# A change to a kernel

A Trainium2 kernel in raw Bass. Each change is traced through the code before it is run; then its result is given, and at the end why.

## The inputs

From the reference program:

~~~python
D_MODEL = 1024
BATCH = 1
SEQ = 1024
DEPTH = 1
DEC_BATCH = 8
DEC_SEQ = 1
PAST_LEN = 2048
PAGE_SIZE = 128
H_A = 4
HD_A = 64
G_B = 4
CHUNK_B = 128
W_B = 256
H_C = 4
HD_C = 64
DILATED_PAIRS = ((128, 1), (512, 4), (2048, 16))
WINDOW_C = 2048
N_BUCKETS = 32
MAX_DIST = 2048
POOL_WINDOWS = (2, 4, 8, 16)
G_D = 4
C_D = 64
POOL_BUF = 15
N_BRANCH = 4
MIX_W = 256
Q_BLOCK = 128
D_IN = 3 * H_A * HD_A + H_A + 2 * W_B + 3 * H_C * HD_C + G_D * C_D
N_EXPERTS = 16
N_GROUPS = 4
TOP_K = 2
D_EXPERT = 256
ALPHA = (2 * DEPTH) ** 0.25
BETA = (8 * DEPTH) ** -0.25
LN_EPS = 1e-5
NEG_INF = -1e30
kernel_name = 'hybrid_fox_gmlp_dilated_pool_moe_step'
~~~

The reference program's inputs, by name, type and shape:

~~~text
x_prompt: float32 [1, 1024, 1024]
x_sample: float32 [8, 1, 1024]
cache_k_a: float32 [1, 160, 128, 4, 64]
cache_v_a: float32 [1, 160, 128, 4, 64]
cache_logf_a: float32 [1, 160, 128, 4]
state_k_c: float32 [1, 8, 2048, 4, 64]
state_v_c: float32 [1, 8, 2048, 4, 64]
state_pool_d: float32 [1, 8, 15, 256]
page_table: int32 [8, 16]
w_in: float32 [1, 1024, 2308]
b_forget: float32 [1, 4]
sgu_ln_g: float32 [1, 256]
sgu_ln_b: float32 [1, 256]
w_spatial: float32 [1, 4, 128, 128]
b_spatial: float32 [1, 4, 128]
t5_table: float32 [32, 4]
w_pool: float32 [1, 4, 64, 64]
pool_scale: float32 [1, 256]
w_gate: float32 [1, 1024, 4096]
b_gate: float32 [1, 4, 1024]
w_branch: float32 [1, 4, 256, 1024]
w_out: float32 [1, 1024, 1024]
ln1_g: float32 [1, 1024]
ln1_b: float32 [1, 1024]
w_router: float32 [1024, 16]
b_router: float32 [16]
w1: float32 [1, 16, 1024, 256]
w3: float32 [1, 16, 1024, 256]
w2: float32 [1, 16, 256, 1024]
ln2_g: float32 [1, 1024]
ln2_b: float32 [1, 1024]
~~~

## The kernel

This version passes the check below. Parts that the changes do not touch are left out, as marked.

~~~python
import math
from contextlib import ExitStack
import numpy as np
import concourse.bass as bass
from concourse import mybir
F32 = mybir.dt.float32
F32R = mybir.dt.float32r
BF16 = mybir.dt.bfloat16
U16 = mybir.dt.uint16
I32 = mybir.dt.int32
U32 = mybir.dt.uint32
ALU = mybir.AluOpType
ACT = mybir.ActivationFunctionType
AX = mybir.AxisListType
P = 128
D = 1024
KD = D // P
SEQ = 1024
NT = SEQ // P
NB = 8
TOK = SEQ + NB
CH = TOK // 3
# ... lines 23 to 26 left out
W = 256
# ... lines 28 to 30 left out
ALPHA = 2.0 ** 0.25
# ... lines 32 to 37 left out
OVER = (2 * TOK - 2) // P
SLOTS = (NE + OVER) * P
TBW = SEQ + P
# ... lines 41 to 43 left out
TILE_ORDER = (8, 0, 1, 2, 3, 4, 5, 6, 7)
RORDER = (8, 0, 1, 2, 3, 4, 5, 6, 7)
VFA_ORDER = (2, 3, 4, 5, 6, 7, 0, 1)
PROJECTED = ([("uv", t) for t in TILE_ORDER] + [("vfa", NT)] + [("vfa", t) for t in VFA_ORDER[:2]] + [("qka", NT)]
             + [("vfa", t) for t in VFA_ORDER[2:]]
             + [("qka", t) for t in TILE_ORDER[1:]] + [("qkc", NT), ("vpd", NT)]
             + [(c, t) for c in ("qkc", "vpd") for t in TILE_ORDER[1:]])
MERGED = (1, 3, 2, 0)
OUT_SLOT = {1: 0, 3: 1, 2: 2, 0: 3}
SC = {"qka": 0, "vfa": 512, "qkc": 772, "vpd": 1284}
SW = 1796
def rows(t):
    return P if t < NT else NB
def build(nc, a):
    ctx = ExitStack()
    with ctx:
        names = [0]
        BASE = 16512
        def at(off, shape, dt=F32):
            names[0] += 1
            return ctx.enter_context(placed(nc, f"b{names[0]}_{off}", shape, dt, BASE + off))
        sems = {}
# ... lines 66 to 72 stand in the diff
            "ys2": ("kdma0", 192), "ys3": ("kdma1", 256),
            "os": ("softplus", 2), "x2": ("v_done", 1), "vo": ("lpre", 1), "heads": ("ltot", 1),
        }
        def S(name):
            name = GOES_ON.get(name, (name, 0))[0]
            if name not in sems:
                sems[name] = ctx.enter_context(nc.semaphore(name))
            return sems[name]
        def N(name, count):
            return GOES_ON.get(name, (name, 0))[1] + count
        TOKB = KD * TOK * 4
        XT, OT, MT, RING = 0, TOKB, 2 * TOKB, 3 * TOKB
        RINGB = TOKB + 8192
        QK = RING + RINGB
        VR = QK + 16384
        PD = VR + 8192
        BI = PD + 8192
        TMP = BI + 16384
        xT = at(XT, [P, KD, TOK])
        oT = at(OT, [P, 4, 2, TOK])
        mT = at(MT, [P, KD, TOK])
        w_ring = at(RING, [P, 2, KD, 512])
        uv = at(QK, [P, NT + 1, 512])
        qT = at(QK, [P, 2, SEQ])
        kT = at(QK + 8192, [P, 2, SEQ])
        va = at(VR, [P, NT, W])
        vp = at(VR, [P, NT, 512])
        fb = at(BI, [P, H, SEQ])
        tb = at(BI, [P, H, SEQ])
# ... lines 102 to 161 left out
        OB = TOKB // 4
# ... lines 163 to 169 left out
        halves = [at(PSB, [P, SEQ]), at(PSB + 4096, [P, SEQ])]
        pbuf = [halves + [at(OT + 2 * (TOKB // 4) + o, [P, SEQ]) for o in (0, 4096)],
                halves + [at(MT, [P, SEQ]), at(MT + 4096, [P, SEQ])]]
# ... lines 173 to 181 left out
        dT = at(RING, [P, 2, TOK])
        sd = at(PSB + 7168, [P, W])
        spool = at(RING + 16384, [P, 16, W])
        ps = ctx.enter_context(nc.psum_tensor("ps", [P, 8, 512], F32))
# ... lines 186 to 222 left out
        xH, xL = at(RING, [P, KD, TOK], F32R), at(XT, [P, KD, TOK], F32R)
        oH, oL = at(QK, [P, 4, 2, TOK], F32R), at(OT, [P, 4, 2, TOK], F32R)
# ... lines 225 to 229 left out
        WORDER = RORDER
# ... lines 231 to 233 left out
        wo_lo = [at(OT + OB, [P, KD, 512], F32R), at(XT, [P, KD, 512], F32R)]
        wo_hi = [at(QK, [P, KD, 512], F32R), at(XT + 16384, [P, KD, 512], F32R)]
        mL = at(MT, [P, KD, TOK], F32R)
        mring = at(QK + 16384, [P, 3, KD, P], F32R)
# ... lines 238 to 244 left out
        xin = at(OT + 3 * OB, [P, 2, D])
# ... lines 246 to 278 left out
        for nm, shape, dt in (("before", [P, P], F32), ("ones2", [P, P], F32), ("valid", [P, 9], F32), ("tileno", [P, OVER], F32),
                              ("brow", [P, 16], F32), ("first", [P, 16], F32), ("base", [P, 16], F32), ("token", [P, 9], F32)):
# ... lines 281 to 325 left out
            return [p for p in range(max(0, last - 3), last + 1)]
        assert sorted(QUEUE) == list(range(NE + OVER))
        def emit_sp2(sp):
            def merge_weights(first, last):
                with sp.Fori(first // 2, last // 2) as i:
                    for u in range(2):
                        w0 = sp.snap(i * 2 + (1 + u), min_val=1, max_val=4 * KD)
                        src = a["w_merge"][bass.ds(i * 2 + u, 1)].rearrange("a p n -> (a p) n")
                        sp.wait_ge(S("merge_free"), w0)
                        sp.dma_start(wg[:, u, :], src).then_inc(S(f"wg{u}"), 16)
            merge_weights(0, 26)
            sp.wait_ge(S("mb"), 72)
            sp.wait_ge(S("heads"), N("heads", 2 * NB))
            for k in range(2):
                sp.dma_start(wo_raw[0][:, 4 * k:4 * k + 4, :], a["w_out"][:, 4 * k:4 * k + 4, 0:512]).then_inc(S("wo0"), 16)
            sp.dma_start(wr[:], a["w_router"]).then_inc(S("wo"), 16)
            sp.dma_start(ln1[0][:], a["ln1_g"].to_broadcast([P, D])).then_inc(S("wo"), 16)
            sp.dma_start(ln1[1][:], a["ln1_b"].to_broadcast([P, D])).then_inc(S("wo"), 16)
            merge_weights(26, 32)
            for nm in ("before", "valid", "tileno", "first", "base", "token"):
                sp.dma_start(rt[nm][:], a[nm]).then_inc(S("rc"), 16)
            sp.dma_start(rt["brow"][:], a["b_router"].to_broadcast([P, NE])).then_inc(S("rc"), 16)
# ... lines 348 to 354 stand in the diff
            for k in range(2):
                sp.dma_start(wo_raw[1][:, 4 * k:4 * k + 4, :], a["w_out"][:, 4 * k:4 * k + 4, 512:D]).then_inc(S(f"wo1_{k}"), 16)
            xs = a["xs"].rearrange("(t p) c -> t p c", p=P)
            used = {}
            def slots_of(q):
                if QUEUE[q] < NE:
                    return xs[QUEUE[q]]
                t = sp.snap(used[q] * QUEUE[q], min_val=0, max_val=NE + OVER - 1)
                return xs[bass.ds(t, 1)].rearrange("o p c -> (o p) c")
            def expert(q):
                if QUEUE[q] < NE:
                    return a["w13"][QUEUE[q]], a["w2"][QUEUE[q]]
                j = QUEUE[q] - NE
                e = sp.value_load(rt["tei"][0:1, j:j + 1], min_val=0, max_val=NE - 1)
                return (a["w13"][bass.ds(e, 1)].rearrange("a p n -> (a p) n"),
                        a["w2"][bass.ds(e, 1)].rearrange("a p n -> (a p) n"))
            def load_w13(m, src):
                half = m % 2
                sp.dma_start(w13_raw[m % 4][:].rearrange("p k n -> p (k n)"), src[:, half * 2048:(half + 1) * 2048],
                             cond=used.get(m // 2)).then_inc(S(f"w13_{m % 4}"), 16)
            def load_w2(q, src):
# ... lines 376 to 384 left out
            def store_x1(s):
                t = WORDER[s]
# ... lines 387 to 397 left out
            sp.wait_ge(S("y1"), NT + 1)
# ... lines 399 to 417 left out
            for q in range(NQ):
# ... lines 419 to 424 left out
                if q + 2 < NQ:
                    sp.wait_ge(S("w2l"), N("w2l", q + 1))
# ... lines 427 to 435 left out
            for s in range(NT + 1):
                t = WORDER[s]
                r = rows(t)
                sp.dma_start(acc[0:r, s, 0:D], a["yd"][t * P:t * P + r, :]).then_inc(S(f"yg{s}"), 16)
            for s in range(NT + 1):
                t = WORDER[s]
# ... lines 442 to 450 left out
        def emit_pe2(pe, mm, tr):
            def mm3(out, hi, lo, mhi, mlo, start, stop):
                mm(out, hi, mhi, start=start, stop=False)
                mm(out, hi, mlo, start=False, stop=False)
                return mm(out, lo, mhi, start=False, stop=stop)
# ... lines 456 to 462 left out
            def spread(n):
                pe.wait_ge(S("dmc"), n)
                mm(ps[:, 4, P:P + 32], mcol[0:32, 0:1].to_broadcast([32, P]), ident[0:32, 0:32],
                   start=True, stop=True).then_inc(S("dmb"), 1)
            def total(n):
                pe.wait_ge(S("dsum"), n)
                mm(ps[:, 4, 2 * P:2 * P + 32], one[:, 0:1].to_broadcast([P, P]), dsum[:], start=True, stop=True).then_inc(S("dtot"), 1)
            def values_of_c(b):
# ... lines 471 to 474 left out
                for r in range(4):
                    w = (b * 4 + r) * H
                    m = mm(ps[32 * r:32 * r + 32, 5 + b % 2, 0:W], pC[:, w:w + 32], vc[b % 2][:, r, :] if r < 3 else v_new[:, b % 2, :],
                           start=True, stop=True)
                m.then_inc(S("dv"), 1)
            def values_a(s):
# ... lines 481 to 486 left out
                for r in range(8 + half):
                    a_, g = half * 8 + r, r % 4
                    w = (b * 17 + a_) * H
                    m = mm(ps[32 * g:32 * g + 32, 5 + b % 2, 0:W], pA[:, w:w + 32], value_tiles[s % 4][:, r, :] if r < 8 else v_new[:, b % 2, :],
                           start=(a_ < 4), stop=(a_ >= 13))
                m.then_inc(S("dv"), 1)
            def heads_out(first, b):
# ... lines 494 to 496 left out
                for f in range(2):
                    m = mm(ps[:, 7, 384 + 2 * (NB * f + b):386 + 2 * (NB * f + b)], vo[:, f * P:(f + 1) * P], sel[:, 2 * f:2 * f + 2],
# ... lines 499 to 516 left out
            pe.wait_ge(S("x2"), N("x2", 2 * KD))
            for j in range(4 * KD):
                n, ch, u = j // KD, j % KD, j % 2
                branch, slot = MERGED[n], OUT_SLOT[MERGED[n]]
                pe.wait_ge(S("wsplit"), 2 * j + 2)
                hi, lo = wH[u], wL[:, u, :]
                for c in range(3):
                    q = 3 * j + c
                    s = ((u + c) % 2) * 2
                    tk = slice(c * CH, (c + 1) * CH)
                    pe.wait_ge(S("mp"), q + 1)
                    for k in range(KD):
                        w = slice(k * P, (k + 1) * P)
                        m = mm3(ps[:, s, 0:CH], hi[:, w], lo[:, w], xH[:, k, tk], xL[:, k, tk], k == 0, k == KD - 1)
                    m.then_inc(S("mg"), 1)
                    if ch == 0 and c == 0:
                        pe.wait_ge(S("os"), N("os", (1, 2, 4, 6)[n]))
                    for f in range(2):
                        w = slice(D + f * P, D + (f + 1) * P)
                        m = mm3(ps[:, s + 1, 0:CH], hi[:, w], lo[:, w], oH[:, slot, f, tk], oL[:, branch, f, tk], f == 0, f == 1)
                    m.then_inc(S("mb"), 1)
                    decode(q)
# ... lines 539 to 562 stand in the diff
                r = rows(WORDER[s])
                pe.wait_ge(S("x1"), s + 1)
                if s == 0:
                    pe.wait_ge(S("wo"), 48)
                else:
                    pe.wait_ge(S("x1T"), s)
                for k in range(KD):
                    m = tr(ps[:, 4 + k // 4, (k % 4) * P:(k % 4) * P + r], acc[0:r, s, k * P:(k + 1) * P], r)
                m.then_inc(S("x1tr"), 1)
            def part_logits(s):
                r = rows(WORDER[s])
                pe.wait_ge(S("x1T"), s + 1)
                if s == BATCHES[2][0]:
                    pe.wait_ge(S("near"), 1)
                elif s == BATCHES[3][0]:
                    pe.wait_ge(S("near"), 2)
                for k in range(KD):
                    g = k % 4
                    m = mm(ps[32 * g:32 * g + 32, part_bank(s), 384:384 + r], wr[:, k, :], x1T[:, k, 0:r],
                           start=(k < 4), stop=(k >= 4))
                m.then_inc(S("plg"), 1)
            def logits(s):
                r = rows(WORDER[s])
                pe.wait_ge(S("lgT"), N("lgT", s + 1))
                if s == 0:
                    pe.wait_ge(S("sel16"), N("sel16", 1))
                mm(ps[0:r, 6 + batch_of(s) % 2, s * NE:(s + 1) * NE], lgT[:, 0:r], sel16[:], start=True, stop=True
                   ).then_inc(S("lg"), 1)
            def positions(b):
                s0, s1 = BATCHES[b]
                pe.wait_ge(S("mask"), b + 1)
                m_ = rt["chosen"][:, s0:s1, :].rearrange("p t e -> p (t e)")
# ... lines 595 to 606 stand in the diff
                    if s == 3:
                        logits(0)
                    part_logits(s - 2)
                if s == 7:
                    pe.wait_ge(S("rc"), 112)
                    positions(0)
                y_half(s, 1)
                if s == 2:
                    part_logits(0)
                else:
                    logits(s - 2)
                x1_transposes(s - 1)
            part_logits(NT - 1)
            logits(NT - 1)
            x1_transposes(NT)
            part_logits(NT)
            positions(2)
            logits(NT)
            positions(3)
            def x_transposes(q):
                u = q % 2
# ... lines 628 to 634 left out
            def hidden(q):
# ... lines 636 to 638 left out
                for half in range(2):
# ... lines 640 to 642 left out
                    for k in range(4):
                        m = mm3(ps[:, u, :], xT_hi[u][:, 4 * half + k, :], xT_lo[u][:, 4 * half + k, :],
                                w13_hi[j][:, k, :], w13_lo[j][:, k, :], half + k == 0, half == 1 and k == 3)
                    m.then_inc(S("hid"), 1)
            def h_transposes(q):
                pe.wait_ge(S("h"), N("h", q + 1))
                if q >= 2:
                    pe.wait_ge(S("hl"), N("hl", q - 1))
# ... lines 651 to 653 left out
            def down(q):
                u = q % 2
                pe.wait_ge(S("hl"), N("hl", q + 1))
                pe.wait_ge(S("w2l"), N("w2l", q + 1))
                for c in range(2):
                    if q >= 1:
                        name = "ya" if c == 0 else "yb"
                        pe.wait_ge(S(name), N(name, q))
                    for f in range(2):
                        cs = slice(c * 512, (c + 1) * 512)
                        m = mm3(ps[:, 2 + c, :], hT_hi[:, u, f, :], hT_lo[:, u, f, :], w2_hi[u][:, f, cs], w2_lo[w2_slot(q)][:, f, cs],
                                f == 0, f == 1)
                    m.then_inc(S("dna" if c == 0 else "down"), 1)
# ... lines 667 to 669 left out
            for q in range(NQ):
# ... lines 671 to 676 left out
                down(q)
                if q + 1 < NQ:
                    h_transposes(q + 1)
        def emit_act2(act):
# ... lines 681 to 687 left out
                        act.activation(s[:], s[:], ACT.Exp).then_inc(S("dex"), 1)
                if VALUES_C <= q < VALUES_C + NB:
                    b = q - VALUES_C
                    act.wait_ge(S("dv"), b + 1)
                    if b:
                        act.wait_ge(S("heads"), N("heads", b))
                    act.copy(vo[:], ps[:, 5 + b % 2, 0:W]).then_inc(S("vo"), 1)
                if VALUES_A <= q < VALUES_A + 2 * NB and (q - VALUES_A) % 2:
                    b = (q - VALUES_A) // 2
                    act.wait_ge(S("dv"), NB + 2 * b + 2)
                    act.wait_ge(S("heads"), N("heads", NB + b))
                    act.copy(vo[:], ps[:, 5 + b % 2, 0:W]).then_inc(S("vo"), 1)
            for q in range(12 * KD):
                if q % 6 == 0:
                    for c in range(2):
                        act.dma_start(xs0[q // 6:q // 6 + 1, c].rearrange("g p n d -> (g p) n d"), z0).then_inc(S("xs0"), 16)
                bias = wg[:, q // 3 % 2, WM:WM + 1]
                act.wait_ge(S("mp"), q + 1)
                act.wait_ge(S("mg"), q + 1)
                act.activation(sg[:, q % 2, :], ps[:, (q % 2) * 2, 0:CH], ACT.Sigmoid, bias=bias).then_inc(S("sgd"), 1)
                decode(q)
# ... lines 709 to 723 stand in the diff
                if s:
                    act.wait_ge(S("plg"), N("plg", s))
                act.copy(x1T[:, :, 0:r], ps[:, 4:6, :].rearrange("p a b -> p (a b)").rearrange("p (k r) -> p k r", r=P)[:, :, 0:r]
                         ).then_inc(S("x1T"), 1)
            def evict_logits(s):
                r = rows(WORDER[s])
                act.wait_ge(S("plg"), N("plg", s + 1))
                if s:
                    act.wait_ge(S("lg"), s)
                act.copy(lgT[:, 0:r], ps[:, part_bank(s), 384:384 + r]).then_inc(S("lgT"), 1)
            def scores(b):
                s0, s1 = BATCHES[b]
                act.wait_ge(S("lg"), s1)
                act.wait_ge(S("zeroed"), 2)
                for s in range(s0, s1):
                    r = rows(WORDER[s])
                    if r < P:
                        act.activation(rt["s"][0:r, s, :], ps[0:r, 6 + b % 2, s * NE:(s + 1) * NE], ACT.Sigmoid)
                        s0 = s + 1
                act.activation(rt["s"][:, s0:s1, :].rearrange("p t e -> p (t e)"), ps[:, 6 + b % 2, s0 * NE:s1 * NE], ACT.Sigmoid
                               ).then_inc(S("score"), 1)
            for s in range(NT + 1):
                if s == 2:
                    evict_x1T(0)
                if s >= 2:
                    evict_logits(s - 2)
# ... lines 750 to 756 stand in the diff
                if s == 7:
                    scores(1)
            def rows_left():
                act.wait_ge(S("scat"), 16 * 2 * (NT + 1))
                act.wait_ge(S("scat_far"), 16 * 2 * (NT + 1))
                act.wait_ge(S("xd"), 16 * (NT + 1))
            def w13_high(m):
                if m == 12:
                    rows_left()
                elif m >= 3:
                    act.wait_ge(S("hid"), N("hid", w13_before(m) + 1))
                act.wait_ge(S(f"w13_{m % 4}"), 16 * (m // 4 + 1))
                act.copy(w13_hi[w13_slot(m)][:].rearrange("p k n -> p (k n)"), w13_raw[m % 4][:].rearrange("p k n -> p (k n)")
                         ).then_inc(S("w13h"), 1)
            def rows_high(q):
                u = q % 2
                if q >= 2:
                    act.wait_ge(S("hid"), N("hid", 2 * (q - 1)))
                for half in range(2):
                    act.wait_ge(S("xtr"), N("xtr", 2 * q + half + 1))
                    act.copy(xT_hi[u][:, 4 * half:4 * half + 4, :].rearrange("p k r -> p (k r)"), ps[:, 4 + half, :]
# ... lines 778 to 783 left out
            def h_evict(q):
                act.wait_ge(S("htr"), N("htr", q + 1))
                if q >= 2:
                    act.wait_ge(S("down"), N("down", q - 1))
                act.copy(hT_hi[:, q % 2].rearrange("p f r -> p (f r)"), ps[:, 6 + q % 2, 0:2 * P]).then_inc(S("hT"), 1)
            def out_low(q):
                u = q % 2
                act.wait_ge(S("dna"), N("dna", q + 1))
# ... lines 792 to 796 left out
                act.activation(yo[q % 4][:, 0:512], ps[:, 2, :], ACT.Copy, scale=gt[:, q % 4, 1:2]).then_inc(S("ya"), 1)
                act.wait_ge(S("down"), N("down", q + 1))
                act.activation(yo[q % 4][:, 512:D], ps[:, 3, :], ACT.Copy, scale=gt[:, q % 4, 1:2]).then_inc(S("yb"), 1)
            def w2_high(q):
# ... lines 801 to 803 left out
                elif q >= 2:
                    act.wait_ge(S("down"), N("down", q - 1))
                act.copy(w2_hi[q % 2][:].rearrange("p k n -> p (k n)"), w2[q % 2][:].rearrange("p k n -> p (k n)")
                         ).then_inc(S("w2h"), 1)
# ... lines 808 to 838 left out
            for s in range(NT + 1):
                r = rows(WORDER[s])
# ... lines 841 to 852 left out
        def emit_dve2(dve, link, out_high, last_item):
            dve.sem_inc(S("mp"), 2)
            def split_weights(g, wait, high_done):
                dve.wait_ge(S(f"wg{g}"), wait)
                dve.tensor_copy(wH[g][:], wg[:, g, 0:WM]).then_inc(S("wsplit"), 1)
                dve.wait_ge(S("wsplit"), high_done)
                dve.tensor_tensor(wL[:, g, 0:WM], wg[:, g, 0:WM], wH[g][:].bitcast(F32), ALU.subtract
                                  ).then_inc(S("wsplit"), 1)
            def split_out_weights(k):
                raw, hi, lo = wo_raw[0][:, k, :], wo_hi[0][:, k, :], wo_lo[0][:, k, :]
                dve.wait_ge(S("wo0"), 32)
                dve.tensor_copy(hi, raw).then_inc(S("wo0h"), 1)
                dve.wait_ge(S("wo0h"), k + 1)
                dve.tensor_tensor(lo, raw, hi.bitcast(F32), ALU.subtract).then_inc(S("wo0s"), 1)
# ... lines 867 to 913 left out
            def decode_out(br, count):
                dve.wait_ge(S("heads"), N("heads", count))
                for f in range(2):
                    for hh in range(2):
                        src = ps[64 * hh:64 * hh + 64, 7, 384 + 16 * f:400 + 16 * f].rearrange("p (b h) -> p b h", h=2)[:, :, hh]
                        m = dve.tensor_copy(oT[64 * hh:64 * hh + 64, 2 * br, f, SEQ:TOK], src)
                link(m)
                new = slice(SEQ, TOK)
# ... lines 922 to 930 left out
            def decode(q):
# ... lines 932 to 947 left out
                if q in (6, 9, 12, 15):
                    split_part(3, (q - 6) // 3, slice(0, TOK))
                if q in (31, 34, 37, 40):
                    split_part(2, (q - 31) // 3, slice(0, SEQ))
                if q in (55, 58, 61, 64):
                    split_part(0, (q - 55) // 3, slice(0, SEQ))
# ... lines 954 to 957 left out
            def merge_weight(j):
                n, ch, u = j // KD, j % KD, j % 2
                for c in range(3):
                    q = 3 * j + c
                    dst = mT[:, ch, c * CH:(c + 1) * CH]
                    dve.wait_ge(S("sgd"), q + 1)
                    dve.wait_ge(S("mb"), q + 1)
                    g = sg[:, (u + c) % 2, :]
                    bp = ps[:, ((u + c) % 2) * 2 + 1, 0:CH]
                    if n == 0:
                        dve.tensor_tensor(dst, g, bp, ALU.mult).then_inc(S("mp"), 1)
                    else:
                        dve.tensor_tensor(prod[:], g, bp, ALU.mult).then_inc(S("mp"), 1)
                        dve.wait_ge(S("mp"), q + 3)
                        dve.tensor_tensor(dst, dst, prod[:], ALU.add).then_inc(S("macc"), 1)
                        dve.wait_ge(S("macc"), q - 3 * KD + 1)
                    if c == 1 and j < 4 * KD - 1:
                        split_weights((j + 1) % 2, 16 * ((j + 1) // 2 + 1), 2 * (j + 1) + 1)
                    decode(q)
                dve.sem_inc(S("merge_free"), 1)
            split_weights(0, 16, 1)
            for f in range(2):
                m = out_low(1, f, slice(0, TOK))
            m.then_inc(S("os"), 1)
            last_item()
            dve.wait_ge(S("out_vc"), 16)
            for j in range(4 * KD - 2):
                merge_weight(j)
# ... lines 986 to 994 stand in the diff
            split_out_weights(KD - 2)
            split_out_weights(KD - 1)
            first_tile(slice(0, KD - 1))
            merge_weight(4 * KD - 1)
            dve.sem_inc(S("merged"), 1)
            first_tile(slice(KD - 1, KD))
# ... lines 1001 to 1010 stand in the diff
            dve.memset(epsb[:], EPS / ALPHA ** 2)
            dve.tensor_reduce(sel16[:], ident[:].rearrange("p (g j) -> p j g", g=4)[:, 0:NE, :], AX.X, ALU.add).then_inc(S("sel16"), 1)
            dve.wait_ge(S("rc"), 112)
            dve.tensor_copy(acc[:, :, D + 3], rt["token"][:])
            dve.memset(rt["pre"][:, 0, :], 0.0)
            link(dve.memset(rt["s"][:], 0.0))
            dve.sem_inc(S("zeroed"), 1)
            for k in range(KD):
# ... lines 1019 to 1034 stand in the diff
                    m = dve.bn_stats(st12[0:r, c, :], z[:, c * 512:(c + 1) * 512])
                link(m)
                link(dve.bn_aggr(mv2[0:r, :], st12[0:r].rearrange("p c s -> p (c s)")))
                dve.tensor_scalar(rv[0:r, 0:1], mv2[0:r, 1:2], EPS, None, ALU.add).then_inc(S("var"), 1)
                dve.wait_ge(S("wo"), 48)
                link(dve.scalar_tensor_tensor(z, z, mv2[0:r, 0:1], ln1[0][0:r, :], ALU.subtract, ALU.mult))
                dve.wait_ge(S("sd"), s + 2)
                link(dve.reciprocal(rv[0:r, 0:1], rv[0:r, 1:2]))
                dve.scalar_tensor_tensor(z, z, rv[0:r, 0:1], ln1[1][0:r, :], ALU.mult, ALU.add).then_inc(S("x1"), 1)
            def ranks(v):
                for j in range(4):
                    n = v.shape[1]
                    if j < 3:
                        dve.tensor_tensor(cmp[:, 0:n, j + 1:4, j], v[:, :, j:j + 1].to_broadcast([P, n, 3 - j]),
                                          v[:, :, j + 1:4], ALU.is_ge)
                    if j > 0:
                        m = dve.tensor_tensor(cmp[:, 0:n, 0:j, j], v[:, :, j:j + 1].to_broadcast([P, n, j]),
                                              v[:, :, 0:j], ALU.is_gt)
                link(m)
            def per_expert(v, n):
                return v.rearrange("p (o e) -> p o e", o=1).to_broadcast([P, n, NE])
            def per_token(v, n):
                return v.rearrange("p (t o) -> p t o", o=1).to_broadcast([P, n, NE])
            def choose(b):
# ... lines 1059 to 1089 left out
                link(dve.tensor_scalar(R["grec"][:, sl], R["gsum"][:, sl], 1e-30, ALPHA, ALU.max, ALU.mult))
# ... lines 1091 to 1127 left out
                cur = 0
                for d in (1, 2, 4, 8):
                    dve.tensor_copy(R["inc"][:, 1 - cur, 0:d], R["inc"][:, cur, 0:d])
                    link(dve.tensor_tensor(R["inc"][:, 1 - cur, d:16], R["inc"][:, cur, d:16], R["inc"][:, cur, 0:16 - d], ALU.add))
                    cur = 1 - cur
                inc = R["inc"][:, 0, :]
                link(dve.tensor_tensor(cmp16[:], per_expert(inc, OVER), per_token(R["tileno"][:], OVER), ALU.is_le))
                link(dve.tensor_reduce(R["te"][:], cmp16[:], AX.X, ALU.add))
                link(dve.tensor_scalar(R["tei"][:, 0:OVER], R["te"][:], float(NE - 1), None, ALU.min))
                link(dve.tensor_scalar(R["tei"][:, OVER:2 * OVER], R["te"][:], NE - 0.5, None, ALU.is_lt))
                dve.tensor_scalar(R["unused"][:], R["te"][:], NE - 0.5, 1e6, ALU.is_gt, ALU.mult)
                link(dve.tensor_scalar(R["first_e"][:], R["te"][:], -1.0, float(NE), ALU.mult, ALU.add))
                dve.sem_inc(S("routed"), 1)
            def far_slots():
                inc = R["inc"][:, 0, :]
                link(dve.tensor_tensor(R["so"][:], inc, R["nt"][:], ALU.subtract))
                link(dve.tensor_scalar(R["so"][:], R["so"][:], float(P), float(NE * P - P) - 1e6, ALU.mult, ALU.add))
                link(dve.tensor_tensor(R["tmp"][:], R["rank"][:], per_expert(R["so"][:], NT + 1), ALU.add))
                link(dve.tensor_tensor(R["tmp"][:], R["tmp"][:], R["over"][:], ALU.mult))
                sums(slice(0, NT + 1))
                link(dve.tensor_scalar(R["slotO"][:].rearrange("p t c -> p c t"), R["slotf"][:], 1e6, None, ALU.add))
# ... lines 1149 to 1155 stand in the diff
                if s == 6:
                    place(0)
                if s == 7:
                    choose(1)
                    place(1)
            def w13_low(m):
                dve.wait_ge(S("w13h"), N("w13h", m + 1))
                raw, lo, hi = (w[:].rearrange("p k n -> p (k n)") for w in (w13_raw[m % 4], w13_lo[w13_slot(m)], w13_hi[w13_slot(m)]))
                dve.tensor_tensor(lo, raw, hi.bitcast(F32), ALU.subtract).then_inc(S("w13l"), 1)
            def rows_low(q):
                u = q % 2
                dve.wait_ge(S(f"xg{u}"), 16 * (q // 2 + 1))
                mine = gt[:, q % 4]
                e = QUEUE[q]
                first = float(NE - e) if e < NE else rt["first_e"][:, e - NE:e - NE + 1]
                dve.tensor_scalar(rt["to"][:, q % 8:q % 8 + 1], xg[:, u, D + 3:D + 4], 0.0 if e < NE else rt["unused"][:, e - NE:e - NE + 1],
                                  4096.0, ALU.add, ALU.add)
                link(dve.tensor_scalar(mine[:, 0:1], xg[:, u, D + 2:D + 3], first, None, ALU.is_equal))
                dve.scalar_tensor_tensor(mine[:, 1:2], xg[:, u, D:D + 1], mine[:, 0:1], xg[:, u, D + 1:D + 2], ALU.mult, ALU.add)
                for half in range(2):
                    dve.wait_ge(S("xh"), N("xh", 2 * q + half + 1))
# ... lines 1177 to 1185 left out
            def w2_low(q):
                dve.wait_ge(S("w2h"), N("w2h", q + 1))
                raw, lo, hi = (w[:].rearrange("p k n -> p (k n)") for w in (w2[q % 2], w2_lo[w2_slot(q)], w2_hi[q % 2]))
                if 0 < q < 4:
                    dve.wait_ge(S("down"), N("down", q))
# ... lines 1191 to 1194 left out
                elif q:
                    dve.wait_ge(S("down"), N("down", q - 1))
                dve.tensor_tensor(lo, raw, hi.bitcast(F32), ALU.subtract).then_inc(S("w2l"), 1)
            def h_low(q):
                u = q % 2
                dve.wait_ge(S("hT"), N("hT", q + 1))
                dve.tensor_tensor(hT_lo[:, u].rearrange("p f r -> p (f r)"), ps[:, 6 + u, 0:2 * P],
                                  hT_hi[:, u].bitcast(F32).rearrange("p f r -> p (f r)"), ALU.subtract).then_inc(S("hl"), 1)
# ... lines 1203 to 1228 left out
            def finish(s):
                r = rows(WORDER[s])
# ... lines 1231 to 1239 left out
        def emit_pool2(pool):
            def scatter(slots, s, c, bound, sem):
                r = rows(WORDER[s])
# ... lines 1243 to 1245 left out
            for b, (s0, s1) in enumerate(BATCHES):
# ... lines 1247 to 1251 left out
            def add_rows(q):
                for p in added_ahead(q):
                    pool.wait_ge(S(f"ys{p % 4}"), N(f"ys{p % 4}", 16 * (p // 4 + 1)))
                pool.wait_ge(S("ya"), N("ya", q + 1))
                pool.wait_ge(S("yb"), N("yb", q + 1))
                pool.indirect_dma_start(a["yd"], bass.IndirectOffsetOnAxis(rt["to"][:, q % 8:q % 8 + 1], 0), yo[q % 4][:], None,
                                        bounds_check=TOK - 1, oob_is_err=False, compute_op=ALU.add).then_inc(S(f"ys{q % 4}"), 16)
# ... lines 1259 to 1267 left out
        def _(sp):
# ... lines 1269 to 1276 left out
            sp.dma_start(xT[:, :, SEQ:TOK], a["xT"][:, :, SEQ:TOK]).then_inc(S("xs"), 16)
# ... lines 1278 to 1302 left out
            sp.wait_ge(S("tb_src"), 1)
# ... lines 1304 to 1352 left out
            for h in range(H):
                src = a["tb_dram"][h, P - 1:P - 1 + P * (TBW - 1)].rearrange("(p u) -> p u", u=TBW - 1)[:, 0:SEQ]
# ... lines 1355 to 1358 left out
        def _(pe):
            mm = nc.tensor.matmul
            def tr(out, in_, n=P):
                return nc.tensor.transpose(out, in_, ident[0:n, 0:n])
            def project(chunk, t):
# ... lines 1364 to 1372 left out
                for k in range(KD):
                    if t == NT:
                        for g in range(4):
                            c = slice(g * cw // 4, (g + 1) * cw // 4)
                            m = mm(ps[32 * g:32 * g + NB, j % 2, 0:cw // 4], xT[:, k, SEQ:TOK], w_ring[:, n % 2, k, c],
                                   start=(k == 0), stop=(k == KD - 1))
                    else:
# ... lines 1380 to 1383 left out
                        hi, lo, whi, wlo = x_hi(chunk, t)[:, k, :], x_lo(chunk, t)[:, k, :], w_part(chunk, k), w_low[n % 2][:, k, 0:cw]
                        mm(ps[:, j % 2, 0:cw], hi, whi, start=(k == 0), stop=False)
                        mm(ps[:, j % 2, 0:cw], hi, wlo, start=False, stop=False)
                        m = mm(ps[:, j % 2, 0:cw], lo, whi, start=False, stop=(k == KD - 1))
# ... lines 1388 to 1395 left out
            for n, (lo, hi) in enumerate(TB_PARTS):
                for h in range(H):
                    m = mm(ps[32 * h:32 * h + 32, 5 + n, 0:hi - lo], t5[:, h:h + 1].to_broadcast([NBUCK + 1, 32]), oh_rev[:, lo:hi],
                           start=True, stop=True)
            m.then_inc(S("tb_mm"), 1)
            for i in range(4):
                m = mm(ps[:, 4, i * H:(i + 1) * H], oh_dec[:, i, :], t5[:], start=True, stop=True)
            m.then_inc(S("tb_mm"), 1)
            def spatial(g):
                if g == 0:
                    pe.wait_ge(S("wsp_m"), 4)
                    pe.wait_ge(S("v_done"), 1)
                    pe.wait_ge(S("tb_src"), 1)
                elif g >= 2:
                    pe.wait_ge(S("ob"), g)
                mm(ps[:, 6 + g % 2, :].rearrange("p (t c) -> p t c", t=NT), wsp[:, g, :],
                   uv[:, 0:NT, W + 64 * g:W + 64 * g + 64], start=True, stop=True).then_inc(S("band_mm"), 1)
            def ob_transposes(*tiles):
                for t in tiles:
                    if t == 0:
                        pe.wait_ge(S("ob"), 5)
                        pe.wait_ge(S("tb_src"), 2)
                    if t >= 2:
                        pe.wait_ge(S("obT"), t - 1)
# ... lines 1420 to 1440 left out
            def qk_transposes(chunk, t, base):
# ... lines 1442 to 1445 left out
                elif chunk == "qka":
                    pe.wait_ge(S("obT"), NT + 1)
# ... lines 1448 to 1454 left out
            def forget():
                pe.wait_ge(S("lpre"), 1)
                mm(ps[0:32, 3, 0:P], lfh[:].rearrange("p h t -> p (h t)"), tri_neg[:], start=True, stop=False)
                mm(ps[0:32, 3, 0:P], lpre[:].rearrange("p h t -> p (h t)"), ones_neg[:], start=False, stop=True).then_inc(S("fb_mm"), 1)
            for i, t in enumerate(TILE_ORDER):
# ... lines 1460 to 1467 left out
            def attention(br, bias_ready, v_of, tail):
                pt_used = [32 * br, 16 * br]
                def scores(u):
# ... lines 1471 to 1474 left out
                    for c in range(0, L, 512):
                        e = min(L, c + 512)
                        for hh in range(2):
                            lo = 64 * hh
                            bank = 2 * hh + (c // 512 if qt >= 4 else u % 2)
                            m = mm(ps[:, bank, 0:e - c], qT[lo:lo + 64, hp, qt * P:(qt + 1) * P], kT[lo:lo + 64, hp, c:e],
# ... lines 1481 to 1483 left out
                    if br == 0:
                        for hh in range(2):
                            bank = 2 * hh + ((L - 1) // 512 if qt >= 4 else u % 2)
                            w = (L - P) % 512
                            mm(ps[:, bank, w:w + P], causal[:, 0, :].bitcast(BF16), causal[:, 1, :].bitcast(BF16), start=False, stop=True).then_inc(S("sc"), 1)
# ... lines 1489 to 1501 left out
                def values(i):
# ... lines 1503 to 1505 left out
                    for a_ in range(2):
                        for hh in range(2):
                            col = 4 * (i % 2) + 2 * a_ + hh
                            mm(ps[64 * hh:64 * hh + 64, 6, W + a_ * P:W + (a_ + 1) * P], arec[:, col:col + 1].to_broadcast([P, 64]), ident[:],
# ... lines 1510 to 1513 left out
                    for k in range(2 * j + 2):
                        lo = 0 if k <= 2 * j else P
                        for hh in range(2):
                            m = mm(ps[64 * hh:64 * hh + 64, 6, lo:2 * P], v_of(k, 2 * hp + hh), pT_of(br, hh)[:, k, lo:2 * P],
# ... lines 1518 to 1530 left out
            def bias_a():
# ... lines 1532 to 1534 left out
                mm(ps[:, 5, 0:32], trisA[:], ltot[:], start=True, stop=True).then_inc(S("lsuf"), 1)
# ... lines 1536 to 1539 left out
            for i, t in enumerate(TILE_ORDER):
# ... lines 1541 to 1545 left out
            for i, t in enumerate(TILE_ORDER):
# ... lines 1547 to 1550 left out
            for g in range(4):
# ... lines 1552 to 1555 left out
                mm(pg[:, 1:NT, :], bands[:, g, 1, :], vp[:, 1:NT, col], start=True, stop=False)
                mm(pg[:, 1:NT, :], bands[:, g, 2, :], vp[:, 0:NT - 1, col], start=False, stop=True)
                mm(pg[:, 0, :], bands[:, g, 0, :], vp[:, 0, col], start=True, stop=True).then_inc(S("band_mm"), 1)
            pe.wait_ge(S("dn"), 5)
            for t in range(NT + 1):
                if t >= 2:
                    pe.wait_ge(S("dT"), t - 1)
# ... lines 1563 to 1569 left out
            pe.wait_ge(S("dT"), NT + 1)
            for f in range(2):
                for c in range(3):
# ... lines 1573 to 1575 left out
                    mm(ps[:, n % 2, 0:CH], wpb[:, f, :], dT[:, f, c * CH:(c + 1) * CH],
# ... lines 1577 to 1581 left out
            emit_pe2(pe, mm, tr)
        @block.scalar
        def _(act):
            def evict(chunk, t):
# ... lines 1586 to 1613 left out
                elif chunk == "vfa":
                    if t == VFA_ORDER[6]:
                        act.wait_ge(S("obT"), NT + 1)
# ... lines 1617 to 1652 left out
            for i, t in enumerate(TILE_ORDER):
# ... lines 1654 to 1663 left out
            act.wait_ge(S("tb_mm"), 1)
            for n, (lo, hi) in enumerate(TB_PARTS):
                m = act.copy(tb_row[:, lo:hi], ps[:, 5 + n, 0:hi - lo])
            m.then_inc(S("tb_src"), 1)
            act.wait_ge(S("tb_mm"), 2)
            act.copy(bC[:].rearrange("p s h -> p (s h)"), ps[:, 4, 0:16]).then_inc(S("tb_src"), 1)
# ... lines 1670 to 1738 left out
            for i, t in enumerate(TILE_ORDER):
# ... lines 1740 to 1753 left out
        def _(dve):
# ... lines 1755 to 1787 left out
            for i, t in enumerate(TILE_ORDER):
# ... lines 1789 to 1826 left out
            def to_oT(n_branch, sem_in, sem_out, tiles=range(NT + 1)):
                for t in tiles:
                    r = rows(t)
                    dve.wait_ge(S(sem_in), t + 1)
                    dst = oT[:, n_branch, :, t * P:t * P + r] if n_branch is not None else dT[:, :, t * P:t * P + r]
                    dve.tensor_copy(dst, ps[:, 4 + t % 2, 0:2 * P].rearrange("p (f r) -> p f r", f=2)[:, :, 0:r]
                                    ).then_inc(S(sem_out), 1)
            for i in range(3):
                to_oT(1, "ob_tr", "obT", (2 * i, 2 * i + 1))
                x_low("vfa", VFA_ORDER[5 + i])
                w_lows("qka", 2 * i + 2, 2 * i + 4)
            to_oT(1, "ob_tr", "obT", (6, 7, 8))
# ... lines 1839 to 1976 left out
            for g, w in enumerate(WINDOWS):
# ... lines 1978 to 1987 left out
            to_oT(None, "d_tr", "dT")
            def out_high(n, f, cols):
                return dve.tensor_copy(oH[:, OUT_SLOT[n], f, cols], oT[:, n, f, cols])
            def side_c(u):
# ... lines 1992 to 2003 left out
                elif u == 15:
                    for f in range(2):
                        m = out_high(1, f, slice(0, TOK))
                    link(m)
            last_item = attention(1, lambda h, qt: tb[:, h, SEQ - P - P * qt:SEQ], side_c)
            emit_dve2(dve, link, out_high, last_item)
        @block.gpsimd
        def _(pool):
# ... lines 2012 to 2020 left out
            pool.dma_start(fb[:].rearrange("p h s -> p (h s)"), a["f_dram"].rearrange("h s -> (h s)").rearrange("(o n) -> o n", o=1)
                           .to_broadcast([P, H * SEQ])).then_inc(S("fdma"), 16)
# ... lines 2023 to 2033 left out
            def load_keys_c(b):
# ... lines 2035 to 2037 left out
                for n, (w, d) in enumerate(DILATED):
                    pool.dma_start(kc[:, n, :], a["state_k"][b, PAST - w:PAST:d, :]).then_inc(S("kc"), 16)
            def load_values_c(b):
                if b >= 2:
                    pool.wait_ge(S("dv"), b - 1)
                for n, (w, d) in enumerate(DILATED):
# ... lines 2044 to 2123 left out
def constants():
# ... lines 2125 to 2129 left out
    for u in range(TBW):
        d = SEQ - 1 - u
# ... lines 2132 to 2136 left out
    for n, (w, s) in enumerate(DILATED):
# ... lines 2138 to 2142 left out
    for g, w in enumerate(WINDOWS):
# ... lines 2144 to 2157 left out
OUTS = {"y_p": (SEQ, D), "y_s": (NB, D), "k_a_p": (SEQ, W), "v_a_p": (SEQ, W), "lf_p": (SEQ, H), "k_a_s": (NB, W),
        "v_a_s": (NB, W), "lf_s": (NB, H), "k_c_p": (SEQ, W), "v_c_p": (SEQ, W), "k_c_s": (NB, W), "v_c_s": (NB, W),
        "pool_p": (15, W), "pd_s": (NB, W), "vb_s": (NB, W)}
SHAPES = {"y_p": (1, SEQ, D), "y_s": (NB, 1, D), "k_a_p": (1, 1, NT, P, H, HD), "v_a_p": (1, 1, NT, P, H, HD),
          "lf_p": (1, 1, NT, P, H), "k_a_s": (1, NB, 1, H, HD), "v_a_s": (1, NB, 1, H, HD), "lf_s": (1, NB, 1, H),
          "k_c_p": (1, 1, SEQ, H, HD), "v_c_p": (1, 1, SEQ, H, HD), "k_c_s": (1, NB, 1, H, HD),
          "v_c_s": (1, NB, 1, H, HD), "pool_p": (1, 1, 15, W), "pd_s": (1, NB, 1, W), "vb_s": (1, NB, 1, W)}
SCRATCH = {"f_dram": ((H, SEQ), F32), "s_dram": ((NB, SW), F32), "self_dram": ((2, NB * H), F32), "tb_dram": ((H, P * TBW), F32), "xs": ((SLOTS, D + 4), F32),
           "yd": ((TOK, D), F32)}
def lay_out(v):
    v = {k: np.asarray(x) for k, x in v.items()}
    x = np.concatenate([v["x_prompt"].reshape(SEQ, D), v["x_sample"].reshape(NB, D)])
# ... lines 2170 to 2203 left out
~~~

## The check

Each version is built for the chip and then run in the instruction-level simulator with its race detector on. The run must end, and the outputs must be finite and agree with the reference within bounds. A version can fail by a data race, a semaphore race, a deadlock, NaN or inf, wrong values, a read of memory that it has not written, or a refusal by the build. The simulator fills memory that was never written with NaN and refuses most reads of bytes that still belong to an earlier tile.

## Change 1, to the kernel above

~~~diff
--- before.py
+++ after.py
@@ -66,7 +66,7 @@
         GOES_ON = {
             "hid": ("sc", 64), "h": ("sc_free", 64), "hs": ("ex", 64), "htr": ("pv", 16), "hT": ("evicted", 45),
             "xtr": ("proj", 45), "xh": ("pt0", 64), "xl": ("ks", 16), "w13h": ("kq", 8), "w13l": ("dv", 24),
-            "w2h": ("sgd", 96), "w2l": ("wsplit", 64), "hl": ("mlo", 10), "dna": ("tb_mm", 2), "down": ("tb_src", 2), "ya": ("obT", 9), "yb": ("dT", 9),
+            "w2h": ("sgd", 96), "w2l": ("wsplit", 64), "hl": ("mlo", 9), "dna": ("tb_mm", 2), "down": ("tb_src", 2), "ya": ("obT", 9), "yb": ("dT", 9),
             "fdma": ("lfg", 128), "selfd": ("lfg", 160), "kc": ("lfg", 192), "sinit": ("idx", 1), "self": ("wsp_m", 4), "selfs": ("tbl", 48),
             "vdma2": ("kdma0", 128), "vdma3": ("kdma1", 128), "vc0": ("lfg", 704), "vc1": ("vc1", 0),
             "plg": ("po_mm", 6), "lgT": ("oDn", 6), "sel16": ("fb", 1),
@@ -348,7 +348,11 @@
             def load_x(s):
                 t = WORDER[s]
                 r = rows(t)
-                sp.dma_start(xin[0:r, s % 2, :], a["x"][t * P:t * P + r, :]).then_inc(S(f"xin{s % 2}"), 16)
+                if r < P:
+                    for g in range(4):
+                        sp.dma_start(xin[32 * g:32 * g + r, s % 2, 0:W], a["x"][t * P:t * P + r, g * W:(g + 1) * W]).then_inc(S(f"xin{s % 2}"), 16)
+                else:
+                    sp.dma_start(xin[:, s % 2, :], a["x"][t * P:t * P + r, :]).then_inc(S(f"xin{s % 2}"), 16)
             load_x(0)
             load_x(1)
             sp.wait_ge(S("mb"), 96)
@@ -539,24 +543,30 @@
             def y_half(s, n):
                 t = WORDER[s]
                 r = rows(t)
-                if s >= 2:
+                if s >= 3:
                     pe.wait_ge(S("z"), s - 1)
-                pe.wait_ge(S("mlo"), s + 2 if s else 1)
-                if s == 0 and n == 0:
+                pe.wait_ge(S("mlo"), s + 1 if s >= 2 else 1)
+                if s == 1 and n == 0:
                     pe.wait_ge(S("sgd"), 95)
                 if n == 0:
                     pe.wait_ge(S("wo0s"), 8)
                 for k in range(KD):
-                    if s == 0 and n == 0 and k == KD - 1:
+                    if s == 1 and n == 0 and k == KD - 1:
                         pe.wait_ge(S("mlo"), 2)
-                    if n == 1 and s == 0:
+                    if n == 1 and s == 1:
                         pe.wait_ge(S("wo1s"), k + 1)
-                    if s == NT and n == 1 and k == 5:
-                        positions(1)
-                    m = mm3(ps[0:r, (s % 2) * 2 + n, :], mring[:, s % 3, k, 0:r], mL[:, k, t * P:t * P + r],
+                    m = mm3(ps[0:r, ((s + 1) % 2) * 2 + n, :], mring[:, s % 3, k, 0:r], mL[:, k, t * P:t * P + r],
                             wo_hi[n][:, k, :], wo_lo[n][:, k, :], k == 0, k == KD - 1)
                 if n == 1:
                     m.then_inc(S("y1"), 1)
+            def y_sample():
+                pe.wait_ge(S("wo1s"), KD)
+                for k in range(KD):
+                    for i, w_ in enumerate((wo_hi, wo_lo)):
+                        for g in range(4):
+                            m = mm(ps[32 * g:32 * g + NB, 4, 0:W], mT[:, k, SEQ:TOK], w_[g // 2][:, k, g % 2 * W:g % 2 * W + W].bitcast(F32),
+                                   start=(k == 0 and i == 0), stop=(k == KD - 1 and i == 1))
+                m.then_inc(S("y1"), 1)
             def batch_of(s):
                 return sum(s >= b1 for _, b1 in BATCHES)
             def x1_transposes(s):
@@ -595,12 +605,13 @@
                 w = NE * (s1 - s0)
                 mm(ps[:, 6 + b % 2, 144:144 + w], rt["before"][:], m_, start=True, stop=True)
                 mm(ps[:, 6 + b % 2, 256:256 + w], rt["ones2"][:], m_, start=True, stop=True).then_inc(S("pos"), 1)
-            y_half(0, 0)
             y_half(1, 0)
-            y_half(0, 1)
+            y_half(2, 0)
             y_half(1, 1)
+            y_sample()
             for s in range(2, NT + 1):
-                y_half(s, 0)
+                if s > 2:
+                    y_half(s, 0)
                 if s == 2:
                     x1_transposes(0)
                 else:
@@ -709,15 +720,15 @@
             def merged_high(s):
                 t = WORDER[s]
                 r = rows(t)
-                if s >= 3:
+                if s >= 4:
                     act.wait_ge(S("y1"), s - 2)
                 act.copy(mring[:, s % 3, :, 0:r], mT[:, :, t * P:t * P + r]).then_inc(S("mhi"), 1)
             act.wait_ge(S("merged"), 1)
-            merged_high(1)
+            merged_high(2)
             for k in range(KD):
                 act.wait_ge(S(f"wo1_{k // 4}"), 16)
                 act.copy(wo_hi[1][:, k, :], wo_raw[1][:, k, :]).then_inc(S("wo1h"), 1)
-            merged_high(2)
+            merged_high(3)
             def evict_x1T(s):
                 r = rows(WORDER[s])
                 act.wait_ge(S("x1tr"), s + 1)
@@ -750,7 +761,7 @@
                     evict_x1T(s - 1)
                 act.wait_ge(S("var"), s + 2)
                 act.activation(rv[:, 1:2], rv[:, 0:1], ACT.Sqrt).then_inc(S("sd"), 1)
-                if s + 3 <= NT:
+                if s and s + 3 <= NT:
                     merged_high(s + 3)
                 if s == 5:
                     scores(0)
@@ -986,9 +997,9 @@
                 if j >= 3 * KD:
                     split_out_weights(j - 3 * KD)
             def first_tile(chunks):
-                t = WORDER[0]
+                t = WORDER[1]
                 r = rows(t)
-                hi, m = mring[:, 0, chunks, 0:r], mT[:, chunks, t * P:t * P + r]
+                hi, m = mring[:, 1, chunks, 0:r], mT[:, chunks, t * P:t * P + r]
                 link(dve.tensor_copy(hi, m))
                 dve.tensor_tensor(mL[:, chunks, t * P:t * P + r], m, hi.bitcast(F32), ALU.subtract).then_inc(S("mlo"), 1)
             merge_weight(4 * KD - 2)
@@ -1001,10 +1012,10 @@
             def merged_low(s):
                 t = WORDER[s]
                 r = rows(t)
-                dve.wait_ge(S("mhi"), s)
+                dve.wait_ge(S("mhi"), s - 1)
                 m = mT[:, :, t * P:t * P + r]
                 dve.tensor_tensor(mL[:, :, t * P:t * P + r], m, mring[:, s % 3, :, 0:r].bitcast(F32), ALU.subtract).then_inc(S("mlo"), 1)
-            merged_low(1)
+            merged_low(2)
             dve.memset(rt["ones2"][:], 1.0)
             dve.memset(cmp[:], 0.0)
             dve.memset(rv[:], 1.0)
@@ -1019,16 +1030,21 @@
                 dve.wait_ge(S("wo1h"), k + 1)
                 dve.tensor_tensor(wo_lo[1][:, k, :], wo_raw[1][:, k, :], wo_hi[1][:, k, :].bitcast(F32), ALU.subtract
                                   ).then_inc(S("wo1s"), 1)
-            merged_low(2)
+            merged_low(3)
             R = rt
             def normed(s):
                 r = rows(WORDER[s])
-                dve.wait_ge(S(f"xin{s % 2}"), 16 * (s // 2 + 1))
-                dve.wait_ge(S("y1"), s + 1)
+                dve.wait_ge(S(f"xin{s % 2}"), 16 * (s // 2 + 1) + (48 if s % 2 == 0 else 0))
+                dve.wait_ge(S("y1"), max(2, s + 1))
                 z = acc[0:r, s, 0:D]
-                for n in range(2):
-                    m = dve.scalar_tensor_tensor(z[:, n * 512:(n + 1) * 512], xin[0:r, s % 2, n * 512:(n + 1) * 512], ALPHA,
-                                                 ps[0:r, (s % 2) * 2 + n, :], ALU.mult, ALU.add)
+                if r < P:
+                    for g in range(4):
+                        m = dve.scalar_tensor_tensor(z[:, g * W:(g + 1) * W], xin[32 * g:32 * g + r, 0, 0:W], ALPHA,
+                                                     ps[32 * g:32 * g + r, 4, 0:W], ALU.mult, ALU.add)
+                else:
+                    for n in range(2):
+                        m = dve.scalar_tensor_tensor(z[:, n * 512:(n + 1) * 512], xin[0:r, s % 2, n * 512:(n + 1) * 512], ALPHA,
+                                                     ps[0:r, ((s + 1) % 2) * 2 + n, :], ALU.mult, ALU.add)
                 link(m)
                 dve.sem_inc(S("z"), 1)
                 for c in range(2):
@@ -1149,7 +1165,7 @@
                 dve.sem_inc(S("far"), 1)
             for s in range(NT + 1):
                 normed(s)
-                if s + 3 <= NT:
+                if s and s + 3 <= NT:
                     merged_low(s + 3)
                 if s == 5:
                     choose(0)
~~~

### Trace

1. The diff, hunk by hunk.
   - `GOES_ON`: the offset of `hl` on `mlo` goes from 10 to 9.
   - SP `load_x`: the 8-row tile arrives as four DMAs into `xin` partitions 32g, 64 on `xin0` in all.
   - PE: `y_half` gets new waits and banks `((s + 1) % 2) * 2 + n`, and loses its inner call of `positions(1)`. `y_sample` is added on bank 4.
   - PE driver: opens with tiles 1 and 2 and `y_sample`; `y_half(2, 0)` leaves the loop.
   - ACT: `merged_high` starts at 2, its `y1` wait starts at s=4, and the loop skips s=0.
   - DVE: `first_tile` takes `WORDER[1]` in `mring` slot 1. `merged_low` starts at 2 with `mhi` threshold s-1. `normed` reads bank 4 or the shifted banks, with new `xin` and `y1` thresholds. The loop skips s=0.

2. `mlo` and `hl`. `first_tile` is emitted twice (2), then `merged_low` runs for 2 and 3, then for 4 to 8, which makes 7. The total is 9, which matches ("mlo", 9). `y_half(2)` waits for 3, which is `merged_low(2)`; `y_half(8)` waits for 9. These counts agree.

3. `mhi` and the ring. ACT emits tiles 2, 3, then 4 to 8, so tile s brings `mhi` to s-1, as `merged_low` asks. Is a slot overwritten early? Tile 4 takes slot 1, last read by `y_half(1, 1)`, which brings `y1` to 1; the wait is for 2. Tile 5 takes slot 2, read by tile 2, which brings `y1` to 3; the wait is for 3. Tile 8 waits for 6, reached by tile 5 in the same slot. Tile 3 takes slot 0, which now has no earlier tile. The ring holds.

4. `y1`. `y_half(1, 1)` gives 1, `y_sample` gives 2, tile 2 gives 3, and tile 8 gives 9. `normed(0)` and `normed(1)` wait for 2, `normed(2)` for 3. The SP wait for NT + 1 = 9 can be met.

5. Banks of `y_half`. Tile 1 uses 0 and 1, tile 2 uses 2 and 3, tile 3 uses 0 and 1 behind `z` >= 2, which is `normed(1)`. The merge's q=94 used banks 0 and 1, and q=95 used 2 and 3. `y_half(1, 0)` writes only bank 0 behind `sgd` >= 95. `y_half(2, 0)` waits for `mlo` 3, which DVE emits after `merge_weight(31)`, itself behind `sgd` 96. Bank 1 is first written after that wait too. No conflict is found there.

6. `y_sample`. It writes the four quadrants of bank 4, one group in each. Start is only at k == 0, i == 0, and the Trainium skill's PSUM page says that clearing is per bank and 32-partition quadrant, so the four groups do not clear each other. Do its operands hold full values? `mL` lies at MT, over `mT`, but tile 8 is no longer passed to `first_tile` or `merged_low`, so columns SEQ:TOK keep the merged fp32 values. `wo1s` >= 8 covers half 1, and `wo0s` >= 8 was waited for by `y_half`. `x1_transposes(0)` overwrites bank 4 only behind `x1` >= 1, after `normed(0)` has read it. This closes.

7. `xin`. Tile 0 gives 64 on `xin0`; tile 2 gives 80. `normed(2)` waits 16*2 + 48 = 80, and `normed(0)` waits 16 + 48 = 64. `xin1` keeps 16 per tile. In `normed(0)` the two inputs are `xin[32g...]` in SBUF and bank 4 in PSUM, so there is one SBUF tensor and one PSUM tensor, which is legal. The waits before later `load_x` calls are left out.

8. `mring` slot 1 is now written by DVE before `merge_weight(31)`, where slot 0 was written. Which late decode buffers lie at QK + 16384 + 4096 is in lines left out, so nothing is concluded from it.

9. The removed call. Old text: `if s == NT and n == 1 and k == 5: positions(1)`. Is it issued elsewhere? The PE sequence after the change, run by hand:
   - before the loop: `y_half(1, 0)`, `y_half(2, 0)`, `y_half(1, 1)`, `y_sample()`;
   - s=2: transposes 0, `y_half(2, 1)`, `part_logits(0)`, transposes 1;
   - s=3: `y_half(3, 0)`, `logits(0)`, `part_logits(1)`, `y_half(3, 1)`, `logits(1)`, transposes 2;
   - s=7: `y_half(7, 0)`, `part_logits(5)`, `positions(0)` after the `rc` wait, `y_half(7, 1)`, `logits(5)`, transposes 6;
   - s=8: `y_half(8, 0)`, `part_logits(6)`, `y_half(8, 1)`, `logits(6)`, transposes 7;
   - tail: `part_logits(7)`, `logits(7)`, transposes 8, `part_logits(8)`, `positions(2)`, `logits(8)`, `positions(3)`.
   No printed line issues batch 1. `y_sample` does not hold it either.

10. What goes with it. `positions(b)` waits for `mask` >= b + 1, writes counts to bank 6 + b % 2, and ends with `.then_inc(S("pos"), 1)`. Batch 1 therefore never gets its prefix and total products in bank 7, and `pos` gets three increments in place of four.

11. The consumer. DVE at s=7 runs `choose(1)` and `place(1)`, and only then `normed(8)`. The body of `place` is left out; its batch's counts exist only in bank 7 after `positions(1)`, so its natural threshold is `pos` >= 2. `positions(0)` gives 1. The next increment is in `positions(2)`, which PE reaches after `x1_transposes(8)`. That waits for `x1` >= 9, signalled at the end of `normed(8)`, which DVE runs only after `place(1)`. The cycle is: `place(1)` needs `pos` 2, PE needs `x1` 9, and DVE is held in `place(1)`.

12. Could another increment release it? `positions(2)` also needs `mask` >= 3, from a later `choose(2)` on the same DVE queue. Both routes lead back to DVE. If the hidden wait were weaker, `place(1)` would read other bytes in bank 7 and give wrong slots, which would be wrong values or an uninitialised read. A matching `pos` wait is by far the likelier form.

13. Weighing. The ring, `mlo`, `y1`, `xin` and bank changes agree with their thresholds. The missing `positions(1)` is met on every schedule. DVE is expected to stop in `place(1)` at s=7 and PE at the last transposes, so the forecast is a deadlock.

Verdict before the run: it deadlocks (chance of passing: 4 in 100).

### Result

The version deadlocked.

~~~text
DeadlockException: Deadlock detected!
simulate(): machine quiescent with 22 timeline(s) still parked — deadlock:
  core 0 I-11213: parked on SemWait { wait: SyncWait { sync_type: semaphore, id: 236, ant_name: Some("var"), wait_mode: sem_ge_imm, wait_value: Some(10), wait_reg: None }, receive_overhead_ns: 8 }
  core 0 I-14184: parked on SemWait { wait: SyncWait { sync_type: semaphore, id: 233, ant_name: Some("pos"), wait_mode: sem_ge_imm, wait_value: Some(2), wait_reg: None }, receive_overhead_ns: 7 }
  core 0 I-15475: parked on SemWait { wait: SyncWait { sync_type: semaphore, id: 234, ant_name: Some("near"), wait_mode: sem_ge_imm, wait_value: Some(2), wait_reg: None }, receive_overhead_ns: 8 }
[cut]
~~~

## Trying a fix

Steps 9 to 11 name it: no line issues `positions(1)`, so `pos` stays at 1 against the parked wait for 2, and `var` 10 is ACT waiting for `normed(8)`. The waiter on `near` 2 is not identified; the list is cut. Batch 1's call must return before `x1_transposes(8)`.

~~~diff
--- before.py
+++ after.py
@@ -556,4 +556,6 @@
                     if n == 1 and s == 1:
                         pe.wait_ge(S("wo1s"), k + 1)
+                    if s == NT and n == 1 and k == 5:
+                        positions(1)
                     m = mm3(ps[0:r, ((s + 1) % 2) * 2 + n, :], mring[:, s % 3, k, 0:r], mL[:, k, t * P:t * P + r],
                             wo_hi[n][:, k, :], wo_lo[n][:, k, :], k == 0, k == KD - 1)
~~~

`choose(1)` precedes `place(1)` and needs nothing of tile 8, so `mask` can reach 2, `positions(1)` runs, and `pos` reaches 2 before `normed(8)`. It writes bank 7 while the interrupted group of tile 8 is in bank 3, so the accumulation survives. Later batches keep their order. The remaining risk is a fault that the deadlock hid, such as decode buffers under `mring` slot 1 or left-out waits around `xin`. Chance of passing: 89 in 100.

The patched version passed the check.

The run confirms that batch 1's call frees the queues; it was not run on a chip. The patch cures the fault. It gives up the change's removal of the call from tile 8's group and nothing else. Another place, not run, is the loop at s=8, before `y_half(s, 1)`. "must return before `x1_transposes(8)`" is too late a bound: the call has to precede `logits(7)`. That `choose(1)` "needs nothing of tile 8" rests on its left-out body.

## Why change 1 failed

The deciding rule is that a wait needs an increment which its own cycle does not hold back; it follows from the code. Before the change, the call inside `y_half` put that increment ahead of the tail on the PE queue. The Trainium skill's page on debugging hangs lists unsatisfiable semaphore waits as a cause of kernel hangs, so a chip would hang too (not run).

The trace in hindsight. The forecast was right, and for the real cause. Step 9 decided it by listing PE calls and finding batch 1 issued nowhere; step 11 then closed a cycle that holds. Step 13 is wrong in one detail: it expects PE to stop at the last transposes, but by the printed code PE gets no further than the tail's `logits(7)`. That call needs the `lgT` count of `evict_logits(7)`, which the ACT loop does not issue before its wait for `var` 10. The verdict does not change. Steps 11 and 12 inferred the wait inside `place` from a left-out body. The message confirms a parked wait of that value and so settles the doubt in step 12 about a weaker one. Steps 7 and 8 left unprinted waits and buffers open; the patched version keeps those same changes and passed the simulator, which settles nothing about the chip.

To carry over. When a change deletes or moves a helper call, list every remaining call of that helper with its argument, and check that each batch's semaphore count can still be reached before the consumer that the rest of the queue depends on.
